# A change to a kernel

A Trainium2 kernel in raw Bass. Each change is traced through the code before it is run; then its result is given, and at the end why.

## The inputs

From the reference program:

~~~python
D_MODEL = 1024
BATCH = 1
SEQ = 1024
DEPTH = 2
DEC_BATCH = 8
DEC_SEQ = 4
PAST_LEN = 512
PAGE_SIZE = 128
N_MIXERS = 2
N_A_LAYERS = (DEPTH + 1) // 2
N_B_LAYERS = DEPTH // 2
N_HEADS = 8
HEAD_DIM = D_MODEL // N_HEADS
N_KV_HEADS = 2
GROUP = N_HEADS // N_KV_HEADS
IDX_HEADS = 8
IDX_DIM = 64
TOPK_MAX = 256
Q_BLOCK = 128
POOL_WINDOWS = (2, 4, 8, 16)
N_POOL_GROUPS = len(POOL_WINDOWS)
POOL_GROUP_DIM = D_MODEL // N_POOL_GROUPS
POOL_STATE = max(POOL_WINDOWS) - 1
D_FF = 4 * D_MODEL
RMS_EPS = 1e-6
Q_W = N_HEADS * HEAD_DIM
KV_W = N_KV_HEADS * HEAD_DIM
QI_W = IDX_HEADS * IDX_DIM
PROJ_SPLITS = (Q_W, Q_W + KV_W, Q_W + 2 * KV_W, Q_W + 2 * KV_W + QI_W, Q_W + 2 * KV_W + QI_W + IDX_DIM)
D_PROJ = Q_W + 2 * KV_W + QI_W + IDX_DIM + IDX_HEADS
kernel_name = 'dsa_pool_hybrid_step'
_drawn_inputs = setup_inputs
def setup_inputs(seed: int = 0) -> dict:
    key = jax.random.key(seed)
    ks = jax.random.split(key, 24)
    f32 = jnp.float32
    n_pages = PAST_LEN // PAGE_SIZE
    n_used = DEC_BATCH * n_pages
    n_pool = n_used + n_used // 4
    def nrm(k, shape, s):
        return jax.random.normal(k, shape, f32) * s
    page_table = jax.random.permutation(ks[6], n_pool)[:n_used].reshape(DEC_BATCH, n_pages).astype(jnp.int32)
    return {
        'x_prompt': nrm(ks[0], (BATCH, SEQ, D_MODEL), 1.0),
        'x_sample': nrm(ks[1], (DEC_BATCH, DEC_SEQ, D_MODEL), 1.0),
        'cache_k': nrm(ks[2], (N_A_LAYERS, n_pool, PAGE_SIZE, N_KV_HEADS, HEAD_DIM), 1.0),
        'cache_v': nrm(ks[3], (N_A_LAYERS, n_pool, PAGE_SIZE, N_KV_HEADS, HEAD_DIM), 1.0),
        'cache_kidx': nrm(ks[4], (N_A_LAYERS, n_pool, PAGE_SIZE, IDX_DIM), 1.0),
        'state_pool': nrm(ks[5], (N_B_LAYERS, DEC_BATCH, POOL_STATE, D_MODEL), 1.0),
        'page_table': page_table,
        'c_prompt': nrm(ks[7], (BATCH, D_MODEL), 1.0),
        'c_sample': nrm(ks[8], (DEC_BATCH, D_MODEL), 1.0),
        'norm_mix_g': 1.0 + nrm(ks[9], (DEPTH, D_MODEL), 0.05),
        'norm_ffn_g': 1.0 + nrm(ks[10], (DEPTH, D_MODEL), 0.05),
        'w_mod': nrm(ks[11], (DEPTH, D_MODEL, 6 * D_MODEL), 0.5 * D_MODEL ** -0.5),
        'b_mod': nrm(ks[12], (DEPTH, 6 * D_MODEL), 0.02),
        'dsa_w_in': nrm(ks[13], (N_A_LAYERS, D_MODEL, D_PROJ), D_MODEL ** -0.5),
        'dsa_w_o': nrm(ks[14], (N_A_LAYERS, N_HEADS * HEAD_DIM, D_MODEL), (N_HEADS * HEAD_DIM) ** -0.5),
        'pool_w': nrm(ks[15], (N_B_LAYERS, N_POOL_GROUPS, POOL_GROUP_DIM, POOL_GROUP_DIM), POOL_GROUP_DIM ** -0.5),
        'pool_scale': 1.0 + nrm(ks[16], (N_B_LAYERS, D_MODEL), 0.1),
        'w_up': nrm(ks[17], (DEPTH, D_MODEL, D_FF), D_MODEL ** -0.5),
        'w_down': nrm(ks[18], (DEPTH, D_FF, D_MODEL), D_FF ** -0.5),
        'final_norm_g': 1.0 + nrm(ks[19], (D_MODEL,), 0.05),
    }
def setup_inputs(seed=0):
    import zlib
    import numpy as np
    out = dict(_drawn_inputs(seed))
    spreads = {}
    factors = {}
    for name, (base, spread) in spreads.items():
        noise = np.random.default_rng([zlib.crc32(name.encode()), seed]).standard_normal(out[name].shape)
        drawn = base * np.exp(spread * noise) if base else spread * noise
        out[name] = __import__('jax').numpy.asarray(drawn.astype(out[name].dtype))
    for name, factor in factors.items():
        out[name] = (out[name] * factor).astype(out[name].dtype)
    return out
~~~

## The kernel

This version passes the check below. Parts that the changes do not touch are left out, as marked.

~~~python
from contextlib import ExitStack
import numpy as np
import concourse.bass as bass
from concourse import mybir
ALU = mybir.AluOpType
ACT = mybir.ActivationFunctionType
F32 = mybir.dt.float32
F32R = mybir.dt.float32r
I32 = mybir.dt.int32
D = 1024
SEQ = 1024
NB = 8
# ... lines 13 to 16 left out
HEADS = 8
HD = 128
KV = 2
GROUP = HEADS // KV
# ... lines 21 to 24 left out
QW, KW, IW = HEADS * HD, KV * HD, IH * ID
EPS = 1e-6
P = 128
KT8 = D // P
NS = NB * DT
ROWS = SEQ + NS
NC = 3
CW = ROWS // NC
LASTP = SEQ - 2 * CW
TILES = SEQ // P
NVEC = 6 * KT8
UNIT = KT8 * P
# ... lines 37 to 46 left out
LATE, EARLY = slice(0, 4), slice(4, 7)
LATE_V, LATE_A, EARLY_A, EARLY_V = [0, 1], [2, 3], [4, 5], 6
SIGNED = slice(2, 6)
# ... lines 50 to 52 left out
AHEAD = 3
FB = 8
U_IN, N_IN = 0, 17
U_Q = 9
U_KIWI = 6
U_O = U_IN + N_IN
U_MLP0 = U_O + 16
# ... lines 60 to 113 left out
def hybrid_step(nc, x_prompt, x_sample, cache_k, cache_v, cache_kidx, state_pool, page_table, c_prompt, c_sample,
# ... lines 115 to 117 left out
    with ctx:
        top = [(nc.sbuf_base + 63) // 64 * 64]
        def at(name, shape, dt, offset):
            assert offset + 4 * int(np.prod(shape[1:])) <= nc.sbuf_usable_end, name
            return nc.alloc_sbuf_tensor_at(name, shape, dt, offset=offset)
        def sb(name, shape, dt=F32):
            offset = top[0]
            top[0] = (offset + 4 * int(np.prod(shape[1:])) + 31) // 32 * 32
            return at(name, shape, dt, offset)
        def region(start):
            here = [start]
            def put(name, shape, dt=F32):
                offset = here[0]
                here[0] = (offset + 4 * int(np.prod(shape[1:])) + 31) // 32 * 32
                return at(name, shape, dt, offset)
# ... lines 133 to 143 left out
        x = sb("x", [P, KT8, ROWS])
        wraw = sb("wraw", [P, 2, UNIT])
        whi = sb("whi", [P, 2, UNIT], F32R)
        wlo = sb("wlo", [P, 2, UNIT], F32R)
        r1 = top[0]
        hhi = sb("hhi", [P, KT8, ROWS], F32R)
# ... lines 150 to 155 stand in the diff
        kiwi = top[0]
        ki2 = sb("ki2", [P, ROWS])
        wi = sb("wi", [P, ROWS])
        vt = at("vt", [P, KV, ROWS], F32, kiwi)
        put = region(r1)
# ... lines 161 to 169 left out
        assert mrow.manual_sbuf_range[1] <= s1
        put = region(s1)
        hf = put("hf", [P, KT8, ROWS])
        n1 = hf.manual_sbuf_range[1]
# ... lines 174 to 181 left out
        put = region(s1)
        hidh = put("hidh", [P, 4, ROWS], F32R)
        hidl = put("hidl", [P, 4, ROWS], F32R)
        assert hidl.manual_sbuf_range[1] <= n1
        put = region(relu.manual_sbuf_range[0])
        hrow = put("hrow", [P, 2, SEQ])
        assert hrow.manual_sbuf_range[1] <= squ.manual_sbuf_range[1]
        put = region(squ.manual_sbuf_range[1])
        band = put("band", [P, B_ALL])
        hrow_p = at("hrow_p", [PS, D], F32, hrow.manual_sbuf_range[0])
        srow = put("srow", [NB * PS, D])
        hrow_s = at("hrow_s", [P, D], F32, hlo.manual_sbuf_range[0] + 7 * 4 * ROWS)
        root_sb = at("root_sb", [P, SEQ], F32, hlo.manual_sbuf_range[0] + 5 * 4 * ROWS)
        tt2 = at("tt2", [P, 2, SEQ], F32, diag.manual_sbuf_range[0])
        assert tt2.manual_sbuf_range[1] <= tt.manual_sbuf_range[1]
        put = region(r1)
        yrow = put("yrow", [P, 4, D])
        put = region(x.manual_sbuf_range[0])
# ... lines 200 to 209 left out
        assert ptb.manual_sbuf_range[1] <= x.manual_sbuf_range[1]
        ki_hi = at("ki_hi", [P, SEQ], F32R, tie.manual_sbuf_range[0])
        ki_lo = at("ki_lo", [P, SEQ], F32R, tie_run.manual_sbuf_range[0])
        junk_a = at("junk_a", [P, SEQ], F32, tie.manual_sbuf_range[0])
        junk_v = at("junk_v", [P, SEQ], F32, tie_run.manual_sbuf_range[0])
        put = region(s1)
        mraw_q = [put(f"mraw_q{i}", [P, KT8, 256]) for i in range(3)]
        mrow_q = put("mrow_q", [P, 2, 256])
        assert mrow_q.manual_sbuf_range[1] <= n1
        put = region(s1)
# ... lines 220 to 224 left out
        assert moved.manual_sbuf_range[1] <= n1
        qa = at("qa", [P, 2, IH // 2, P], F32R, wlo.manual_sbuf_range[0])
        qb = at("qb", [P, 2, IH // 2, P], F32R, qa.manual_sbuf_range[1])
        assert qb.manual_sbuf_range[1] <= wlo.manual_sbuf_range[1]
        mraw_w = [at(f"mraw_w{i}", [P, KT8, 256], F32, t.manual_sbuf_range[0]) for i, t in enumerate((wraw, whi))]
        put = region(qi.manual_sbuf_range[0])
        mraw_i = [put(f"mraw_i{i}", [P, KT8, 256]) for i in range(2)]
        kpg = put("kpg", [P, 2, PAGES, KW])
        assert kpg.manual_sbuf_range[1] <= wi.manual_sbuf_range[1]
        put = region(r1)
        ssm = put("ssm", [P, 2, SL])
        qps = put("qps", [P, NB, KV, HEADS * DT])
# ... lines 237 to 239 left out
        kts = put("kts", [P, 2, KV, PAST])
        assert kts.manual_sbuf_range[1] <= s1
        put = region(kts.manual_sbuf_range[0])
        vn = put("vn", [DT, NB, KW])
        mks = put("mks", [P, 2, SL])
        pts = put("pts", [P, 2, PAGES + 1, P])
        assert pts.manual_sbuf_range[1] <= s1
        put = region(r1)
# ... lines 248 to 254 stand in the diff
        def wide(i):
            return pair[i][:, :, :].rearrange("p a b -> p (a b)")
        ident = cst[:, C_ID:C_ID + P]
        def score_of(t):
# ... lines 259 to 276 left out
        down_ready, down_empty = sem("down_ready"), sem("down_empty")
# ... lines 278 to 308 left out
        p_t, p_copied, pv_ready, pv_empty = sem("p_t"), sem("p_copied"), sem("pv_ready"), sem("pv_empty")
        split_hi, vlo, gated, lo_done = sem("split_hi"), sem("vlo"), sem("gated"), sem("lo_done")
# ... lines 311 to 383 left out
        def raw_count(u):
            return 16 * (u // 2 + 1)
# ... lines 386 to 392 left out
        def split_unit_hi(act, u, slot, landed, free):
            act.wait_ge(raw_in[slot], landed)
            if free is not None:
                act.wait_ge(*free)
            act.activation(whi[:, slot, :], wraw[:, slot, :], ACT.Copy).then_inc(hi_ready, 1)
        def split_unit_lo(pool, u, slot):
            pool.wait_ge(hi_ready, u + 1)
            pool.tensor_tensor(wlo[:, slot, :], wraw[:, slot, :], whi[:, slot, :], ALU.subtract).then_inc(lo_ready, 1)
# ... lines 401 to 404 left out
        def norm_rows(pe, sn):
            def ready(c, k):
# ... lines 407 to 412 left out
            return ready
        def products(pe, out, slot, w, cols, ks, hi, lo, c, ready=None):
            wh = whi[:, slot, :].rearrange("p (k c) -> p k c", c=w)
            wl = wlo[:, slot, :].rearrange("p (k c) -> p k c", c=w)
            r = slice(c * CW, (c + 1) * CW)
            for n, (kw, kr) in enumerate(ks):
                if ready is not None:
                    ready(c, kr)
# ... lines 421 to 425 left out
        def residual(dve, g, c, d, layer, gate, ps=None):
            dve.wait_ge(down_ready, g + 1)
# ... lines 428 to 442 left out
        def residual_end(dve, gate_count, d):
            dve.wait_ge(gated, gate_count)
            xs = x[:, d, SEQ:ROWS]
# ... lines 446 to 455 left out
        def part_cols(n, part):
            return slice(0, TILES + 1) if n not in PHASED else (slice(0, 6), slice(6, TILES + 1))[part]
# ... lines 458 to 481 left out
        ROW0 = [P * t for t in range(TILES)] + [ROWS - P]
        ROW0_PHASED = [0, P, 2 * P, 3 * P, 4 * P, FRONT - P, FRONT, FRONT + P, ROWS - P]
# ... lines 484 to 486 left out
        def norm_tensor(pe, n, part=0):
            cols = part_cols(n, part)
            for t in range(cols.start, cols.stop):
# ... lines 490 to 492 left out
                ins = pe.matmul(stat(n, slice(t, t + 1)), acc_rows[:, r:r + P], cst[:, C_ONE:C_ONE + 1],
# ... lines 494 to 565 left out
        def split_rows_scalar(act, n, layer, shift):
            tb = T_BASE[split_norms[n]]
            for i in range(24):
                if i == 16:
                    act.wait_ge(t_ready, tb + 17)
                    act.activation(hhi[:, :, SEQ:ROWS], ts[:], ACT.Copy).then_inc(hh_ready, 1)
                act.wait_ge(t_ready, tb + i + 1 + i // 16)
                shifted(act, i, layer, shift, hhi).then_inc(hh_ready, 1)
        def split_rows_vector(dve, n, layer, shift):
            sn = split_norms[n]
            base = H_BASE[sn]
            def lower(i):
# ... lines 578 to 581 left out
                dve.scalar_tensor_tensor(out=hlo[:, d, r], in0=tt[:, i % 4, 0:w],
                                         scalar=mod[:, layer, shift + d, 0:1], in1=hhi[:, d, r],
                                         op0=ALU.add, op1=ALU.subtract).then_inc(lo_done, 1)
            norm_diagonals(dve, n)
            for i in range(24):
                if i == 16:
                    sample_scaled(dve, n, layer, shift, ts[:]).then_inc(t_ready, 1)
                    dve.wait_ge(hh_ready, base + 17)
                    dve.tensor_tensor(hlo[:, :, SEQ:ROWS], ts[:], hhi[:, :, SEQ:ROWS],
                                      ALU.subtract).then_inc(hs_done, 1)
# ... lines 592 to 612 left out
        def front_lower(dve, k, layer, shift):
            dve.wait_ge(hh_ready, H_BASE[SN1] + k + 1)
            dve.scalar_tensor_tensor(out=hlo[:, k, 0:FRONT], in0=tt_front[:, k % 2, :],
                                     scalar=mod[:, layer, shift + k, 0:1], in1=hhi[:, k, 0:FRONT],
                                     op0=ALU.add, op1=ALU.subtract).then_inc(lo_done, 1)
        def back_scalar(act, layer, shift):
            act.wait_ge(t_ready, T_BASE[SN1] + KT8 + 1)
            act.activation(hhi[:, :, SEQ:ROWS], ts[:], ACT.Copy).then_inc(hh_ready, 1)
# ... lines 621 to 624 left out
        def back_vector(dve, layer, shift):
            def lower(k):
                dve.wait_ge(hh_ready, H_BASE[SN1] + KT8 + 1 + k + 1)
                dve.scalar_tensor_tensor(out=hlo[:, k, FRONT:SEQ], in0=tt[:, k % 4, 0:BACK],
                                         scalar=mod[:, layer, shift + k, 0:1], in1=hhi[:, k, FRONT:SEQ],
                                         op0=ALU.add, op1=ALU.subtract).then_inc(lo_done, 1)
            sample_scaled(dve, 1, layer, shift, ts[:]).then_inc(t_ready, 1)
            for k in range(KT8):
# ... lines 633 to 637 left out
                if k == 1:
                    dve.wait_ge(hh_ready, H_BASE[SN1] + KT8 + 1)
                    dve.tensor_tensor(hlo[:, :, SEQ:ROWS], ts[:], hhi[:, :, SEQ:ROWS], ALU.subtract).then_inc(hs_done, 1)
# ... lines 641 to 647 left out
        with nc.Block() as block:
# ... lines 649 to 721 left out
            def _(act):
                act.wait_ge(crow_t, 1)
                act.activation(cexp[:], bank(6)[:, 0:72], ACT.Exp, scale=-1.0).then_inc(cexp_done, 1)
                for i in range(TILES + 1):
                    act.wait_ge(xt_ready, i + 1)
                    n = P if i < TILES else NS
                    act.activation(x[:, :, i * P:i * P + n],
                                   wide(i % 2).rearrange("p (k c) -> p k c", k=KT8)[:, :, 0:n],
                                   ACT.Copy).then_inc(xt_done, 1)
# ... lines 731 to 767 left out
        with nc.Block() as block:
            @block.sync
            def _(sp):
# ... lines 771 to 788 left out
                sp.dma_start(v_p[0, 0].rearrange("(i p) g d -> p i (g d)", p=P), vr[:, 0:TILES, :]).then_inc(out_st, 16)
                sp.dma_start(v_s[0].rearrange("b t g d -> (b t) (g d)"), vr[0:NS, TILES, :]).then_inc(vs_st, 16)
# ... lines 791 to 793 left out
            def _(act):
# ... lines 795 to 797 left out
                def rows_of_v(s):
                    act.wait_ge(vt_t, s + 1)
                    g, i = divmod(s, 2)
                    if s < 4:
                        act.activation(vr[:, 4 * i:4 * i + 4, g * P:(g + 1) * P],
                                       bank(6 + s % 2).rearrange("p (i c) -> p i c", i=4), ACT.Copy).then_inc(vr_done, 1)
                    else:
                        g = s - 4
                        act.activation(vr[0:NS, TILES, g * P:(g + 1) * P], bank(6 + s % 2)[0:NS, 0:P],
                                       ACT.Copy).then_inc(vr_done, 1)
                act.dma_start(y_prompt[0].rearrange("(k p) c -> p k c", p=P), x[:, :, 0:SEQ]).then_inc(x_out, 16)
                act.dma_start(spill_s, x[:, :, SEQ:ROWS]).then_inc(x_out, 16)
# ... lines 810 to 826 left out
            def _(pe):
# ... lines 828 to 842 left out
                for u, c in FIRST:
                    products(pe, turn_bank(u, c)[:, 0:CW], u, P, slice(0, P), [(k, k) for k in range(KT8)],
                             hhi, hlo, c, ready=norm_rows(pe, 0)).then_inc(down_ready, 1)
# ... lines 846 to 849 left out
                for u in range(2, U_Q):
# ... lines 851 to 853 left out
                    for c in range(NC):
                        g = G_IN + 3 * u + c
                        pe.wait_ge(down_empty, g - 2)
                        products(pe, bank(3 + c)[0:m, 0:CW], u % 2, P, slice(0, m),
                                 [(k, k) for k in range(KT8)], hhi, hlo, c).then_inc(down_ready, 1)
# ... lines 859 to 871 left out
            def _(dve):
                split_rows_vector(dve, 0, 0, 0)
                for p, (u, c) in enumerate(FIRST):
                    dve.wait_ge(down_ready, p + 1)
                    dve.tensor_copy(vt[:, u, c * CW:(c + 1) * CW],
                                    turn_bank(u, c)[:, 0:CW]).then_inc(down_empty, 1)
                for u in range(2, U_Q):
                    dst = u_in_dst(u, kt, qt, qi)
                    for c in range(NC):
                        g = G_IN + 3 * u + c
                        r = slice(c * CW, (c + 1) * CW)
                        dve.wait_ge(down_ready, g + 1)
# ... lines 884 to 910 left out
        with nc.Block() as block:
            @block.sync
            def _(sp):
                sp.dma_start(ptb[:], page_table.rearrange("b (o n) -> o (b n)", o=1)).then_inc(pt_in, 16)
                sp.dma_start(qit[:], qi[ID:2 * ID, :, SEQ:ROWS]).then_inc(qit_in, 16)
# ... lines 916 to 1035 left out
            def _(act):
                def upper(j):
# ... lines 1038 to 1042 left out
                    act.activation(qa[0:ID, s], qi[0:ID, :, r], ACT.Copy).then_inc(q_upper, 1)
                    act.activation(moved[ID:P, s], qi[ID:P, :, r], ACT.Copy).then_inc(q_upper, 1)
                act.activation(ki_hi[:], ki2[:, 0:SEQ], ACT.Copy).then_inc(ki_upper, 1)
                upper(0)
                def rows_out(i):
                    n = P if i < TILES else NS
                    act.wait_ge(krow_t, i + 1)
                    act.activation(krow[0:n, i, :], bank(6 + i % 2)[0:n, 0:328], ACT.Copy).then_inc(krow_done, 1)
                for i in range(KROW_FIRST):
                    rows_out(i)
                for kind, n in index_steps:
                    if kind == "sample":
                        if n < NB:
# ... lines 1056 to 1058 left out
                            act.activation(kit[:, n % 2, :], bank(6)[0:ID, :], ACT.Copy).then_inc(kit_done, 1)
# ... lines 1060 to 1081 left out
            def _(dve):
                def rest(j):
                    s, t = j % 2, IDX_TILES[j]
                    r = slice(t * P, (t + 1) * P)
                    for half, (upper, dst) in enumerate(((qa, moved), (moved, qb))):
# ... lines 1087 to 1091 left out
                        dve.tensor_tensor(dst[a, s], qi[a, :, r], upper[a, s], ALU.subtract).then_inc(q_rest, 1)
                dve.wait_ge(ki_upper, 1)
                dve.tensor_tensor(ki_lo[:], ki2[:, 0:SEQ], ki_hi[:], ALU.subtract).then_inc(ki_rest, 1)
# ... lines 1095 to 1160 left out
        with nc.Block() as block:
# ... lines 1162 to 1183 left out
            def _(pe):
# ... lines 1185 to 1188 left out
                def product(p):
# ... lines 1190 to 1195 left out
                    products(pe, bank(2 + p % 4)[:, 0:CW], u % 2, P, slice(0, P), [(k, k) for k in range(KT8)],
                             hhi, hlo, c).then_inc(down_ready, 1)
                def sample(b):
# ... lines 1199 to 1207 left out
                    if b >= 1:
# ... lines 1209 to 1211 left out
                        if a == 0:
                            pe.wait_ge(qprep, 8 + 1 + KV)
# ... lines 1214 to 1247 left out
            def _(act):
# ... lines 1249 to 1257 left out
                for n in range(BITS):
# ... lines 1259 to 1266 left out
                    if n >= KTS_BIT and n - KTS_BIT < NB:
# ... lines 1268 to 1271 left out
                        act.activation(kts[:, b % 2, 0, :], bank(6), ACT.Copy).then_inc(kts_done, 1)
            @block.gpsimd
            def _(pool):
                for u in range(U_Q + 2, N_IN):
                    split_unit_lo(pool, u, u % 2)
                pool.wait_ge(down_ready, G_Q + 24)
# ... lines 1278 to 1280 left out
            def _(dve):
# ... lines 1282 to 1303 left out
                def queries_of_samples():
# ... lines 1305 to 1307 left out
                    for g in range(KV):
                        for r in range(GROUP):
                            h = GROUP * g + r
                            ins = dve.tensor_copy(qps[:, :, g, h * DT:(h + 1) * DT],
                                                  qt[:, h, SEQ:ROWS].rearrange("p (b t) -> p b t", t=DT))
# ... lines 1313 to 1330 left out
                for n in range(BITS):
# ... lines 1332 to 1335 left out
                    for p in range(24):
                        if Q_BIT[p] == n - 1:
                            d, c = divmod(p, NC)
                            dve.wait_ge(down_ready, G_Q + p + 1)
                            dve.tensor_copy(qt[:, d, c * CW:(c + 1) * CW],
# ... lines 1341 to 1391 left out
                ch(dve.tensor_tensor(few[:, c], few[:, c], cand_f[:, c], ALU.subtract))
# ... lines 1393 to 1396 left out
        def mask_steps(dve, col):
# ... lines 1398 to 1402 left out
            ch(dve.tensor_scalar(z, z, cand_f[0:r, col:col + 1], sgn[0:r, col:col + 1], ALU.subtract, ALU.mult))
# ... lines 1404 to 1417 left out
            ch(dve.tensor_scalar(z, run, 1.0, -NEG, ALU.subtract, ALU.mult))
# ... lines 1419 to 1423 left out
        with nc.Block() as block:
# ... lines 1425 to 1428 left out
            def _(pe):
# ... lines 1430 to 1452 left out
                def pv(G):
# ... lines 1454 to 1459 left out
                    for n in range(PAGES):
                        for j in range(4):
                            r = slice(32 * j, 32 * j + 32)
                            pe.matmul(bank(G)[r, 0:KW], pts[:, G, n, r], vpg[4 * G + j][:, n, :], start=(n == 0),
                                      stop=False)
                    for j in range(4):
                        r = slice(32 * j, 32 * j + 32)
                        pe.matmul(bank(G)[r, 0:KW], pts[0:DT, G, PAGES, r], vn[:, 4 * G + j, :], start=False,
                                  stop=True).then_inc(spv_done, 1)
                def turn_results(G):
                    pe.wait_ge(srows_done, G + 1)
                    pe.wait_ge(mod_done, m0 + M_REST)
                    for g in range(KV):
# ... lines 1473 to 1488 left out
            def _(act):
# ... lines 1490 to 1493 left out
                for g in range(2):
                    act.wait_ge(spt_t, g + 1)
                    act.activation(pts[:, g, 0:PAGES, :], bank(2 + 2 * g).rearrange("p (n c) -> p n c", n=PAGES),
                                   ACT.Copy).then_inc(spt_done, 1)
                    act.activation(pts[0:DT, g, PAGES, :], bank(3 + 2 * g)[0:DT, 0:P], ACT.Copy).then_inc(spt_done, 1)
                for G in range(2):
                    act.wait_ge(spv_done, 4 * G + 4)
                    act.activation(srows[:, G, :], bank(G)[:, 0:KW], ACT.Copy).then_inc(srows_done, 1)
            @block.vector
            def _(dve):
# ... lines 1504 to 1542 left out
                for G in range(2):
                    dve.wait_ge(sres_t, G + 1)
                    for h in range(HEADS):
                        g = h // GROUP
                        src = bank(6 + G)[:, g * P:(g + 1) * P].rearrange("p (b h t) -> p h b t", h=HEADS, t=DT)
                        r = slice(SEQ + 4 * DT * G, SEQ + 4 * DT * (G + 1))
                        dve.tensor_copy(qt[:, h, r].rearrange("p (b t) -> p b t", t=DT), src[:, h])
        qk_list = [(t, h) for t in range(TILES) for h in range(HEADS)]
        turn_list = [(t, h, a) for t, h in qk_list for a in range((t + 4) // 4)]
        PV_AFTER = AHEAD + GROUP
        with nc.Block() as block:
            @block.sync
            def _(sp):
                for u in range(U_O, U_O + 2):
                    load_unit(sp, u, raw8(u % 2), dsa_w_o[0, :, (u - U_O) * P:(u - U_O + 1) * P].rearrange(
# ... lines 1558 to 1561 left out
            def _(pe):
                def qk(n):
# ... lines 1564 to 1567 left out
                    for s in range((L + 511) // 512):
                        w = min(512, L - 512 * s)
                        ins = pe.matmul(pair[1 + n % 2][:, s, 0:w], qt[:, h, t * P:(t + 1) * P],
                                        kt[:, h // GROUP, 512 * s:512 * s + w], start=True, stop=True)
# ... lines 1572 to 1581 left out
                        ins.then_inc(p_t, 1)
                def pv(m, part):
                    t, g = divmod(m, KV)
                    if part == 0:
                        pe.wait_ge(p_copied, turns_of(GROUP * m + GROUP - 1)[-1][0] + 1)
# ... lines 1587 to 1593 stand in the diff
                N = len(qk_list)
                for n in range(N + PV_AFTER):
                    if n < N:
                        qk(n)
                    if 0 <= n - AHEAD < N:
                        turn(n - AHEAD)
                    if n >= PV_AFTER:
                        pv(*divmod(n - PV_AFTER, GROUP))
            @block.scalar
            def _(act):
                def copies(n):
                    t, h = qk_list[n]
                    for m, a in turns_of(n):
                        act.wait_ge(p_t, m + 1)
                        k = min(4, t + 1 - 4 * a)
# ... lines 1609 to 1627 stand in the diff
                    L = P * (t + 1)
# ... lines 1629 to 1634 stand in the diff
                    dve.wait_ge(exp_done, n + 1)
# ... lines 1636 to 1648 stand in the diff
                        mask = score_of(t) if t in IDX_TILES else causal[:, P - t * P:2 * P]
                        if t + 1 in IDX_TILES[1:]:
                            if h == 0:
                                masking = mask_steps(dve, COL_OF[t + 1])
                            else:
# ... lines 1654 to 1662 left out
                    if 1 <= n <= N:
                        recip(n - 1)
                    if n >= PV_AFTER + GROUP and (n - PV_AFTER) % GROUP == 0:
                        take_pv((n - PV_AFTER) // GROUP - 1)
# ... lines 1667 to 1673 left out
        with nc.Block() as block:
            @block.sync
            def _(sp):
                for j in range(2, 16):
                    load_unit(sp, U_O + j, raw8((U_O + j) % 2), dsa_w_o[0, :, (j % KT8) * P:(j % KT8 + 1) * P].rearrange(
                        "(k p) c -> p k c", p=P))
                for k in range(2):
                    load_unit(sp, U_MLP0 + k, raw8((U_MLP0 + k) % 2), w_up[0, :, k * P:(k + 1) * P].rearrange(
                        "(k p) c -> p k c", p=P))
            @block.scalar
# ... lines 1684 to 1697 stand in the diff
                    if p in O_UNIT_AT:
                        u = U_O + O_UNIT_AT[p]
                        split_unit_hi(act, u, u % 2, raw_count(u), (down_ready, G_O + p + 1))
                    if B0 + 1 <= p < B0 + 5:
                        for k in (2 * (p - B0 - 1), 2 * (p - B0 - 1) + 1):
                            front_shifted(act, k, 0, 24)
                    act.wait_ge(down_empty, G_O + p + 1)
# ... lines 1705 to 1712 stand in the diff
                        split_unit_lo(pool, u, u % 2)
                    if d:
# ... lines 1715 to 1722 stand in the diff
                        pe.wait_ge(hi_ready, u + 1)
                        pe.wait_ge(lo_ready, u + 1)
# ... lines 1725 to 1731 stand in the diff
                        norm_spread(pe, 1, 0)
                norm_tensor(pe, 1, 1)
            @block.vector
            def _(dve):
                def add_up(p):
# ... lines 1737 to 1747 stand in the diff
                norm_diagonals(dve, 1, 0)
                for k in range(KT8):
                    front_scaled(dve, k, 0, 24)
                    if k:
                        front_lower(dve, k - 1, 0, 24)
# ... lines 1753 to 1757 left out
        def mlp_block(layer, u0, g0, gates0):
# ... lines 1759 to 1766 left out
            with nc.Block() as block:
# ... lines 1768 to 1798 left out
                def _(act):
                    def unit(i, k):
                        landed = raw_count(u0 + k)
                        act.wait_ge(raw_in[slot(k)], i * 64 + landed)
                        if k < 2:
                            act.wait_ge(down_ready, i * 24 + (g0 - 6 + 6 * k))
# ... lines 1805 to 1807 left out
                        else:
                            act.wait_ge(down_ready, i * 24 + (g0 + 6 * (k - 5)))
                        act.activation(whi[:, slot(k), :], wraw[:, slot(k), :], ACT.Copy).then_inc(hi_ready, 1)
# ... lines 1811 to 1844 left out
                    for m in range(KT8):
# ... lines 1846 to 1848 left out
                        if n_out == 4:
                            act.wait_ge(sq_ready if m else acc_first, sq_place(n_out, m, 2) + 1 if m else 3 * n_out)
                            act.activation(x[:, m, :], x[:, m, :], ACT.Copy,
                                           scale=gains[:, 32 + m:33 + m]).then_inc(hf_ready, 1)
                @block.gpsimd
                def _(pool):
                    def steps(i, ks):
                        for k in ks:
                            pool.wait_ge(hi_ready, i * 8 + (u0 + k + 1))
                            pool.tensor_tensor(wlo[:, slot(k), :], wraw[:, slot(k), :], whi[:, slot(k), :],
                                               ALU.subtract).then_inc(lo_ready, 1)
# ... lines 1860 to 1865 left out
                def _(pe):
# ... lines 1867 to 1869 left out
                    def steps(i, first):
                        for p, (f, c) in enumerate(order_first if first else order):
# ... lines 1872 to 1877 left out
                            products(pe, up_bank(f, c, first)[:, 0:CW], slot(f), P, slice(0, P),
                                     [(k, k) for k in range(KT8)], hhi, hlo, c,
                                     ready=norm_rows(pe, split_norms[n_in]) if first and p < 6 else None
                                     ).then_inc(up_ready, 1)
                        for m in range(KT8):
                            if m % 2 == 0:
                                weights(i, 4 + m // 2)
                            for c in range(NC):
# ... lines 1886 to 1888 left out
                                products(pe, bank(3 + c)[:, 0:CW], slot(4 + m // 2), 256,
                                         slice((m % 2) * P, (m % 2 + 1) * P), [(k, k) for k in range(4)],
                                         hidh, hidl, c).then_inc(down_ready, 1)
# ... lines 1892 to 1899 left out
                def _(dve):
                    def steps(i, first=False):
                        for p, (f, c) in enumerate(order_first if first else order):
# ... lines 1903 to 1908 left out
                            dve.tensor_tensor(hidl[:, f, c * CW:(c + 1) * CW], squ[:, p % 3, :],
                                              hidh[:, f, c * CW:(c + 1) * CW], ALU.subtract).then_inc(hid_ready, 1)
                        for m in range(KT8):
                            for c in range(NC):
                                if residual_at(i, 24, g0 + 3 * m + c, c, m):
                                    dve.wait_ge(gated, i * 8 + (gates0 + m + 1))
                                    xs = x[:, m, SEQ:ROWS]
# ... lines 1916 to 1931 left out
        with nc.Block() as block:
# ... lines 1933 to 1946 left out
            def _(act):
                def rows_in(d):
# ... lines 1949 to 1951 left out
                    act.activation(hrow[:, d % 2, :], wide(0), ACT.Copy).then_inc(hd_in, 1)
                def upper(d):
                    act.wait_ge(band_mm, d + 1)
                    act.activation(hhi[:, d, 0:SEQ], pooled_in(d), ACT.Copy).then_inc(pooled_hi, 1)
                norm_root(act, 2)
                act.wait_ge(root_mm, ROOT0[2] + TILES + 1)
                act.activation(root_sb[:], wide(3), ACT.Copy).then_inc(root_copied, 1)
                for s in range(KT8 + 5):
# ... lines 1960 to 1963 left out
                    if s == 1:
                        act.wait_ge(hs_t, 1)
                        act.wait_ge(hs_zero, 1)
                        act.activation(hrow_s[0:NS, :], wide(1)[0:NS, :], ACT.Copy).then_inc(hs_in, 1)
                    if s in (2, 3):
                        u = U_POOL + s - 2
                        split_unit_hi(act, u, u % 2, raw_count(u), (down_ready, G_POOL))
                    if s == 3:
                        act.wait_ge(sband_mm, 1)
                        act.activation(hhi[:, :, SEQ:ROWS], bank(4)[:, 0:KT8 * NS].rearrange("p (k c) -> p k c", k=KT8),
                                       ACT.Copy).then_inc(spooled_hi, 1)
# ... lines 1975 to 1978 left out
                    if s == KT8 + 2:
                        act.wait_ge(pstate_t, 1)
                        act.activation(hrow_p[:], wide(0)[0:PS, :], ACT.Copy).then_inc(pstate_done, 1)
# ... lines 1982 to 1986 left out
            def _(pool):
                pool.memset(hrow_s[:], 0.0).then_inc(hs_zero, 1)
                for a in range(2):
                    split_unit_lo(pool, U_POOL + a, (U_POOL + a) % 2)
# ... lines 1991 to 1993 left out
            def _(pe):
# ... lines 1995 to 2001 left out
                def windows(d):
                    pe.wait_ge(hd_in, d + 1)
                    if d == 0:
                        pe.wait_ge(band_in, 16)
                        pe.wait_ge(root_copied, 1)
                    elif d == 1:
                        pe.wait_ge(hs_in, 1)
                    else:
                        pe.wait_ge(pooled_hi, d - 1)
                        pe.wait_ge(vlo, 24 + d - 1)
                    o = pooled_in(d)
                    for i in range(TILES):
                        first = (B_0 if i == 0 else B_G) + BW * (d // 2)
                        n = BW if i % 4 < 3 else P
                        h = hrow[:, d % 2, i * P:(i + 1) * P]
                        ins = pe.matmul(o[:, i * P:i * P + n], h, band[:, first:first + n], start=(i == 0),
                                        stop=(i % 4 == 3), skip_group_check=True)
# ... lines 2019 to 2034 left out
                def mixed(d):
                    a = d // 4
                    u = U_POOL + a
                    if d % 4 == 0:
                        pe.wait_ge(hi_ready, u + 1)
                        pe.wait_ge(lo_ready, u + 1)
                    if d % 2 == 0:
                        pe.wait_ge(vlo, 24 + d + 2)
                    if d == 0:
                        pe.wait_ge(spooled_lo, 1)
                    gl, m = divmod(d - 4 * a, 2)
                    for c in range(NC):
                        pe.wait_ge(down_empty, G_POOL + 3 * d + c - 1)
                        products(pe, mixed_in(d, c)[:, 0:CW], u % 2, 256, slice(m * P, (m + 1) * P),
                                 [(2 * gl + k, d // 2 * 2 + k) for k in range(2)], hhi, hlo,
                                 c).then_inc(down_ready, 1)
# ... lines 2051 to 2053 left out
                for k in range(KT8):
                    ins = pe.transpose(wide(1)[0:NS, k * P:(k + 1) * P], hf[:, k, SEQ:ROWS], ident)
# ... lines 2056 to 2073 left out
            def _(dve):
                def lower(d):
                    dve.wait_ge(pooled_hi, d + 1)
                    dve.tensor_tensor(hlo[:, d, 0:SEQ], pooled_in(d), hhi[:, d, 0:SEQ], ALU.subtract).then_inc(vlo, 1)
# ... lines 2078 to 2089 left out
                sample_scaled(dve, 2, 1, 0, hf[:, :, SEQ:ROWS]).then_inc(hs_ready, 1)
                scale(1)
                for s in range(1, KT8 + 2):
# ... lines 2093 to 2099 left out
                    if s == 3:
                        dve.wait_ge(spooled_hi, 1)
                        dve.tensor_tensor(hlo[:, :, SEQ:ROWS], bank(4)[:, 0:KT8 * NS].rearrange("p (k c) -> p k c", k=KT8),
                                          hhi[:, :, SEQ:ROWS], ALU.subtract).then_inc(spooled_lo, 1)
# ... lines 2104 to 2113 left out
        def row_part(i):
            return slice(0, P) if i < TILES else slice(P - NS, P)
        with nc.Block() as block:
# ... lines 2117 to 2126 left out
            def _(dve):
                dve.wait_ge(stat_mm, PART0[4] + 1)
                chain(dve, dve.tensor_scalar(nv[:], stat(4, slice(0, TILES + 1)), EPS, None, ALU.add), "v", vchain)
# ... lines 2130 to 2145 left out
            def _(act):
                norm_root(act, 4)
                act.wait_ge(diag_ready, PART0[4] + 1)
                for i in range(0, TILES + 1, 2):
# ... lines 2150 to 2153 left out
                    act.activation(yrow[r, i % YR, :], turned(i)[r, :], ACT.Copy,
# ... lines 2155 to 2164 left out
def u_in_cols(u):
# ... lines 2166 to 2169 left out
    elif u == U_KIWI:
        c = QW + 2 * KW + IW
        return slice(c, c + ID + IH)
# ... lines 2173 to 2176 left out
    return slice(c, c + P)
def u_in_dst(u, kt, qt, qi):
    if u < 4:
        return kt[:, u - 2, :]
    if u >= U_Q:
        return qt[:, u - U_Q, :]
# ... lines 2183 to 2186 left out
_OUTS = [(1, SEQ, D), (NB, DT, D), (1, 1, SEQ, KV, HD), (1, 1, SEQ, KV, HD), (1, 1, SEQ, ID), (1, 1, PS, D),
         (1, NB, DT, KV, HD), (1, NB, DT, KV, HD), (1, NB, DT, ID), (1, NB, PS, D)]
# ... lines 2189 to 2204 left out
~~~

## The check

Each version is built for the chip and then run in the instruction-level simulator with its race detector on. The run must end, and the outputs must be finite and agree with the reference within bounds. A version can fail by a data race, a semaphore race, a deadlock, NaN or inf, wrong values, a read of memory that it has not written, or a refusal by the build. The simulator fills memory that was never written with NaN and refuses most reads of bytes that still belong to an earlier tile.

## Change 1, to the kernel above

~~~diff
--- before.py
+++ after.py
@@ -150,6 +150,9 @@
         hlo = sb("hlo", [P, KT8, ROWS], F32R)
         s1 = top[0]
         qt = sb("qt", [P, HEADS, ROWS])
+        qth = at("qth", [P, HEADS, ROWS], F32R, s1)
+        qtl = at("qtl", [P, HEADS, ROWS], F32R, hlo.manual_sbuf_range[0])
+        qtw = at("qtw", [P, HEADS, ROWS], F32, hlo.manual_sbuf_range[0])
         kt = sb("kt", [P, KV, ROWS])
         vr = sb("vr", [P, TILES + 1, KW])
         qi = sb("qi", [P, IH // 2, ROWS])
@@ -248,7 +251,7 @@
         ss = put("ss", [P, SR, SEQ])
         causal = put("causal", [P, 2 * P])
         pt = [put("pt0", [P, TILES, GROUP * P]), at("pt1", [P, TILES, GROUP * P], F32, whi.manual_sbuf_range[0])]
-        assert pt[0].manual_sbuf_range[1] <= s1 and pt[1].manual_sbuf_range[1] <= wlo.manual_sbuf_range[1]
+        assert pt[0].manual_sbuf_range[1] <= qtl.manual_sbuf_range[0] and pt[1].manual_sbuf_range[1] <= wlo.manual_sbuf_range[1]
         pair = [ctx.enter_context(nc.psum_tensor(f"pair{i}", [P, 2, 512], F32)) for i in range(4)]
         def bank(i):
             return pair[i // 2][:, i % 2, :]
@@ -1587,7 +1590,7 @@
                         if m >= 2:
                             pe.wait_ge(pv_empty, m - 1)
                     for j in range(part * (t + 1) // GROUP, (part + 1) * (t + 1) // GROUP):
-                        ins = pe.matmul(bank(m % 2), vr[:, j, g * P:(g + 1) * P], pt[m % 2][:, j, :], start=(j == 0),
+                        ins = pe.matmul(bank(m % 2), vr[:, j, g * P:(g + 1) * P], pt[(m + 1) % 2][:, j, :], start=(j == 0),
                                         stop=(j == t))
                     if part == GROUP - 1:
                         ins.then_inc(pv_ready, 1)
@@ -1609,19 +1612,32 @@
                         q = 2 * t + h // GROUP
                         if h % GROUP == 0 and q >= 2:
                             act.wait_ge(pv_ready, q - 1)
-                        act.activation(pt[q % 2][:, 4 * a:4 * a + k, (h % GROUP) * P:(h % GROUP + 1) * P],
+                        act.activation(pt[(q + 1) % 2][:, 4 * a:4 * a + k, (h % GROUP) * P:(h % GROUP + 1) * P],
                                        bank(6 + m % 2)[:, 0:k * P].rearrange("p (j c) -> p j c", j=k),
                                        ACT.Copy).then_inc(p_copied, 1)
+                def take_upper(m):
+                    t, g = divmod(m, KV)
+                    act.wait_ge(pv_ready, m + 1)
+                    act.activation(qth[:, GROUP * g:GROUP * (g + 1), t * P:(t + 1) * P],
+                                   bank(m % 2).rearrange("p (r c) -> p r c", r=GROUP), ACT.Copy).then_inc(split_hi, 1)
+                act.wait_ge(vlo, 1)
+                act.activation(qth[:, :, SEQ:ROWS], qtw[:, :, SEQ:ROWS], ACT.Copy).then_inc(split_hi, 1)
                 N = len(qk_list)
-                for n in range(N + AHEAD):
+                for n in range(N + PV_AFTER + 1):
+                    if AHEAD <= n < N + AHEAD:
+                        copies(n - AHEAD)
+                    if n >= PV_AFTER + GROUP and (n - PV_AFTER) % GROUP == 0:
+                        take_upper((n - PV_AFTER) // GROUP - 1)
+                    if n == N + AHEAD:
+                        act.wait_ge(pv_ready, 2 * TILES - 1)
+                        for u in range(U_O, U_O + 2):
+                            split_unit_hi(act, u, u % 2, raw_count(u), (down_ready, 3 * (U_O - 1)))
                     if n < N:
                         L = P * (qk_list[n][0] + 1)
                         act.wait_ge(neg_done, n + 1)
                         act.activation(ss[:, n % SR, 0:L], ss[:, n % SR, 0:L], ACT.Exp,
                                        bias=small[:, 4 + n % SR:5 + n % SR],
                                        scale=SC_ATT, accum_out=small[:, 8 + n % SR:9 + n % SR]).then_inc(exp_done, 1)
-                    if n >= AHEAD:
-                        copies(n - AHEAD)
             @block.gpsimd
             def _(pool):
                 for n, (t, h) in enumerate(qk_list):
@@ -1629,6 +1645,8 @@
                     pool.wait_ge(rec_done, n + 1)
                     pool.tensor_scalar(ss[:, n % SR, 0:L], ss[:, n % SR, 0:L], small[:, 12 + n % SR:13 + n % SR], None,
                                        ALU.mult).then_inc(prob_done, 1)
+                for u in range(U_O, U_O + 2):
+                    split_unit_lo(pool, u, u % 2)
             @block.vector
             def _(dve):
                 def recip(n):
@@ -1636,13 +1654,18 @@
                     dve.reciprocal(small[:, 12 + n % SR:13 + n % SR], small[:, 8 + n % SR:9 + n % SR]).then_inc(rec_done, 1)
                 def take_pv(m):
                     t, g = divmod(m, KV)
-                    dve.wait_ge(pv_ready, m + 1)
-                    dve.tensor_copy(qt[:, GROUP * g:GROUP * (g + 1), t * P:(t + 1) * P],
-                                    bank(m % 2).rearrange("p (r c) -> p r c", r=GROUP)).then_inc(pv_empty, 1)
+                    dve.wait_ge(split_hi, m + 2)
+                    h, r = slice(GROUP * g, GROUP * (g + 1)), slice(t * P, (t + 1) * P)
+                    dve.tensor_tensor(qtl[:, h, r], bank(m % 2).rearrange("p (r c) -> p r c", r=GROUP), qth[:, h, r],
+                                      ALU.subtract).then_inc(pv_empty, 1)
+                dve.tensor_copy(qtw[:, :, SEQ:ROWS], qt[:, :, SEQ:ROWS]).then_inc(vlo, 1)
                 chain(dve, dve.memset(causal[:, 0:P], 0.0), "v", vchain)
                 chain(dve, dve.tensor_copy(causal[:, P:2 * P], cst[:, C_CM:C_CM + P]), "v", vchain)
                 N = len(qk_list)
                 for n in range(N + PV_AFTER + 1):
+                    if n == 1:
+                        dve.wait_ge(split_hi, 1)
+                        dve.tensor_tensor(qtl[:, :, SEQ:ROWS], qtw[:, :, SEQ:ROWS], qth[:, :, SEQ:ROWS], ALU.subtract)
                     if n < N:
                         t, h = qk_list[n]
                         L = P * (t + 1)
@@ -1684,14 +1707,6 @@
             def _(act):
                 act.dma_start(x[:, :, 0:SEQ], y_prompt[0].rearrange("(k p) c -> p k c", p=P)).then_inc(x_in, 16)
                 act.dma_start(x[:, :, SEQ:ROWS], spill_s).then_inc(x_in, 16)
-                split_unit_hi(act, U_O, U_O % 2, raw_count(U_O), (down_ready, 3 * (U_O - 1)))
-                for i in range(24):
-                    c, k = divmod(i, KT8)
-                    r = slice(c * CW, (c + 1) * CW)
-                    act.activation(hhi[:, k, r], qt[:, k, r], ACT.Copy).then_inc(split_hi, 1)
-                    if i == 7:
-                        u = U_O + 1
-                        split_unit_hi(act, u, u % 2, raw_count(u), (down_ready, 3 * (u - 1)))
                 for p, (d, c) in enumerate(O_TURN):
                     if p == B0 + 1:
                         norm_root(act, 1, 0)
@@ -1705,8 +1720,6 @@
                     square(act, 1, d, c)
             @block.gpsimd
             def _(pool):
-                for u in range(U_O, U_O + 2):
-                    split_unit_lo(pool, u, u % 2)
                 for p, (d, c) in enumerate(O_TURN):
                     if p in O_UNIT_AT and U_O + O_UNIT_AT[p] <= U_MLP0:
                         u = U_O + O_UNIT_AT[p]
@@ -1715,8 +1728,6 @@
                         add_squares(pool, 1, d, (c,))
             @block.tensor
             def _(pe):
-                def row_parts(c, k):
-                    pe.wait_ge(vlo, KT8 * c + k + 1)
                 for p, (d, c) in enumerate(O_TURN):
                     u = U_O + d + (KT8 if c == 2 else 0)
                     if c != 1:
@@ -1725,7 +1736,7 @@
                     if p >= 4:
                         pe.wait_ge(down_empty, G_O + p - 3)
                     products(pe, o_bank(p)[:, 0:CW], u % 2, P, slice(0, P), [(k, k) for k in range(KT8)],
-                             hhi, hlo, c, ready=row_parts if d < 2 else None).then_inc(down_ready, 1)
+                             qth, qtl, c).then_inc(down_ready, 1)
                     if p == B0:
                         norm_tensor(pe, 1, 0)
                     if p == B0 + 1:
@@ -1737,11 +1748,6 @@
                     d, c = O_TURN[p]
                     if residual(dve, G_O + p, c, d, 0, 16, o_bank(p)):
                         residual_end(dve, d + 1, d)
-                for i in range(24):
-                    c, k = divmod(i, KT8)
-                    r = slice(c * CW, (c + 1) * CW)
-                    dve.wait_ge(split_hi, i + 1)
-                    dve.tensor_tensor(hlo[:, k, r], qt[:, k, r], hhi[:, k, r], ALU.subtract).then_inc(vlo, 1)
                 dve.wait_ge(x_in, 32)
                 for p in range(B0 + 1):
                     add_up(p)
~~~

### Trace

1. The hunks in order.
   - Allocation: `qth` (F32R) goes at `s1`, the offset of `qt`. `qtl` (F32R) and `qtw` (F32) go at the offset of `hlo`.
   - The assert on `pt[0]` now bounds it by `qtl`'s start instead of `s1`.
   - PE `pv`: the pt index becomes `(m + 1) % 2`.
   - ACT, attention block: the pt index becomes `(q + 1) % 2`. `take_upper`, a copy of the sample columns, a longer loop and the unit splits are added. Semaphores: `split_hi`, `vlo`, `pv_ready`, `raw_in`, `down_ready`, `hi_ready`.
   - Pool: the two low splits arrive.
   - DVE: `take_pv` waits on `split_hi` and writes `qtl`. A copy to `qtw` increments `vlo` once, and a subtract is added at n = 1.
   - Output-projection block: the ACT splits, Pool splits, PE `row_parts` and the 24-trip DVE loop (24 increments of `vlo`) are removed. The products read `qth, qtl`.

2. Space. `hhi` holds 8·1056·4 = 33792 bytes from `r1`, so `hlo` and `qtl` start at r1 + 33792. `small` uses columns 4, 8 and 12 plus `n % SR`, which indicates SR = 4. Then `ss` is 4·1024·4 = 16384, `causal` 1024 and `pt0` 8·512·4 = 16384, a sum of 33792. Thus `pt[0]` ends exactly at `qtl`, and the `<=` holds on that value of SR.

3. Does the pt swap agree on both sides? ACT writes `pt[(q + 1) % 2]` with q = 2t + h // GROUP, and PE reads `pt[(m + 1) % 2]` with the same numbering. m = 14 uses `pt[1]`, over `whi` and `wlo` (8192 bytes each), and m = 15 uses `pt[0]`. The moved unit splits overwrite `whi` after `act.wait_ge(pv_ready, 2 * TILES - 1)`, a count of 15, when pv of m = 14 has ended. `split_unit_lo` waits on `hi_ready`, so `wlo` is also safe. The `down_ready` wait is 3·16 = 48, met by the projection products of earlier blocks.

4. Sample columns. DVE copies `qt[:, :, SEQ:ROWS]` to `qtw` and increments `vlo` to 1. ACT waits `vlo` 1, reads `qtw`, writes `qth` over the same bytes as `qt`, and increments `split_hi` to 1. At n = 1 DVE waits `split_hi` 1 and subtracts in place, `qtl` over `qtw`, element on element. The chain vlo → split_hi orders the DVE copy before that read. `qk` reads only columns below SEQ, so overwriting the sample columns harms no query. Operands are SBUF F32 and F32R on ACT and DVE.

5. Prompt columns. `take_upper(m)` waits `pv_ready` m + 1, writes `qth` for tile t and group g, and makes `split_hi` m + 2. `take_pv(m)` waits `split_hi` m + 2, reads the same bank and increments `pv_empty`. PE waits `pv_empty` m − 1 before reusing that bank. ACT and DVE reads of the bank are therefore serial, which the Trainium skill's PSUM page requires of two engines in one bank and quadrant. The queries of tile t and group g were read by `qk` instructions ahead of that pv on PE, and the skill says matmuls complete in program order.

6. Can the longer ACT queue stall the attention loop? PV_AFTER = 7 and N = 64.
   - First: ACT at n = 11 calls copies(8), then take_upper(0). pv(0, 3) is in PE iteration 10, before turn(8) in iteration 11.
   - Middle, m = 7: ACT at n = 39 needs PE iteration 38. That iteration's turn(35) needs exponent 35, issued in ACT iteration 35, and its pv needs `pv_empty` 6, from take_pv(5) in DVE iteration 31.
   - Last: n = 67 takes m = 14 and splits units 17 and 18; n = 71 takes m = 15, and the loop ends at 71.
   
   No cycle appears in the printed waits.

7. Output-projection block. Products use `qth, qtl, c` with the layout of `hhi, hlo`. `front_lower` writes `hlo[:, k, 0:FRONT]`, columns of the same shape as `qtl`, so its overlap with PE reads is the same byte for byte as the former reads of `hlo`. Low and high parts of the first two units, `U_O` and `U_O + 1`, come from the previous block. Some waits of this block lie in lines left out, as does the placement of `score_of`; nothing printed shows a clash.

8. Removed increments. `split_hi` now totals 1 + 16 = 17 where it had 24; no later printed wait on it exists. `vlo` now totals 1 before the pool-mixer block where it had 24. Who waits on `vlo` later? The pool-mixer PE code, untouched by the diff, has `pe.wait_ge(vlo, 24 + d - 1)` in `windows(d)` for d ≥ 2 and `pe.wait_ge(vlo, 24 + d + 2)` in `mixed(d)`.

9. Counting them. In that block DVE `lower(d)` increments `vlo` once for each d, at most 8 for KT8 = 8. Before the change the value entered at 24, so windows(2) needed 25, one `lower` done; mixed(0) needed 26, two done. Those meanings fit a base of 24 from the removed loop alone, which leaves no room for other hidden increments. After the change the entry value is 1 and the ceiling 1 + 8 = 9.

10. Could another line lift it? The diff adds one increment, on the `qtw` copy, and edits neither wait. windows(2) asks for 25 and cannot be met even if every `lower` ran. PE stops there: later windows and all `mixed` products are never issued, and engines depending on `band_mm` or `down_ready` wait behind it. No schedule avoids this.

11. Weighing. The aliasing, pt swap and attention ordering close on the printed lines. The stale base of 24 on `vlo` is certain. Attention and the first MLP should run, then the pool-mixer's PE should wait for ever on `vlo` ≥ 25, before any output comparison. The forecast is a deadlock.

Verdict before the run: it deadlocks (chance of passing: 3 in 100).

### Result

The version deadlocked.

~~~text
DeadlockException: Deadlock detected!
simulate(): machine quiescent with 43 timeline(s) still parked — deadlock:
  core 0 I-12643: parked on SemWait { wait: SyncWait { sync_type: semaphore, id: 246, ant_name: Some("pstate_done"), wait_mode: sem_ge_imm, wait_value: Some(1), wait_reg: None }, receive_overhead_ns: 0 }
  core 0 I-12688: parked on SemWait { wait: SyncWait { sync_type: semaphore, id: 238, ant_name: Some("band_mm"), wait_mode: sem_ge_imm, wait_value: Some(3), wait_reg: None }, receive_overhead_ns: 8 }
  core 0 I-12796: parked on SemWait { wait: SyncWait { sync_type: semaphore, id: 135, ant_name: Some("acc_first"), wait_mode: sem_ge_imm, wait_value: Some(7), wait_reg: None }, receive_overhead_ns: 8 }
  core 0 I-12963: parked on SemWait { wait: SyncWait { sync_type: semaphore, id: 228, ant_name: Some("vlo"), wait_mode: sem_ge_imm, wait_value: Some(25), wait_reg: None }, receive_overhead_ns: 29 }
[cut]
~~~

## Trying a fix

Steps 8 to 10 found it: `vlo` >= 25 is PE in `windows(2)`, `band_mm` >= 3 is ACT in `upper(2)` behind it; the list is cut. Both pool-mixer waits need base 1, the `qtw` copy's increment, instead of the removed loop's 24.

~~~diff
--- before.py
+++ after.py
@@ -2015,5 +2015,5 @@
                     else:
                         pe.wait_ge(pooled_hi, d - 1)
-                        pe.wait_ge(vlo, 24 + d - 1)
+                        pe.wait_ge(vlo, 1 + d - 1)
                     o = pooled_in(d)
                     for i in range(TILES):
@@ -2046,5 +2046,5 @@
                         pe.wait_ge(lo_ready, u + 1)
                     if d % 2 == 0:
-                        pe.wait_ge(vlo, 24 + d + 2)
+                        pe.wait_ge(vlo, 1 + d + 2)
                     if d == 0:
                         pe.wait_ge(spooled_lo, 1)
~~~

With base 1, `windows(d)` again waits for d - 1 calls of `lower`, and `mixed(d)` for d + 2; the largest wait, at d = 6, is 9, exactly 1 + 8. The ordering is that of the passing kernel. What remains is a `vlo` or `split_hi` wait in a left-out line, or a wrong value from the aliased tensors that the deadlock hid. The run got past attention and the first MLP, so a pass is likely. Chance of passing: 87 in 100.

The patched version passed the check.

The pass confirms that base 1 frees the pool mixer, and that the aliased tensors and the `pt` swap give values within bounds in the simulator; the patched version was not run on a chip. It cures the fault: each wait stands for the same number of `lower` steps as before change 1, with no order added and nothing of the change given up. Neither edited line was tested alone, and no other printed wait on `vlo` needs mending.

## Why change 1 failed

The deciding rule is in the code: a wait with an absolute count, such as `pe.wait_ge(vlo, 24 + d - 1)`, includes every earlier increment, so its base must equal the total that earlier blocks leave. The deleted DVE loop had supplied that total. A chip would hang too (not run), since no instruction would raise the semaphore far enough; the Trainium skill's page on debugging hangs names unsatisfiable semaphore waits as a cause.

The trace in hindsight. The forecast was right, and steps 8 to 10 decided it.

Step 2 rested on an inferred SR of 4, and step 7 partly on left-out lines. The build accepted the assert on `pt[0]`, so the space suffices, and the pass of the patched version shows no clash in the output-projection block in the simulator.

To carry over. When a change alters how many times a semaphore is incremented, by adding increments or by taking them away, recount the total that is left and check every later absolute wait on that name, in blocks that the diff does not touch as well.
